# A change to a kernel

A Trainium2 kernel in raw Bass. Each change is traced through the code before it is run; then its result is given, and at the end why.

## The inputs

From the reference program:

~~~python
D_MODEL = 1024
BATCH = 1
SEQ = 512
DEPTH = 1
MLA_HEADS = 8
MLA_Q_LORA = 256
MLA_KV_LORA = 128
MLA_NOPE = 64
MLA_ROPE = 32
MLA_V = 64
MLA_QK = MLA_NOPE + MLA_ROPE
MLA_WIDTH = MLA_HEADS * MLA_V
ROPE_THETA = 10000.0
FOX_HEADS = 8
FOX_HEAD_DIM = 64
FOX_WIDTH = FOX_HEADS * FOX_HEAD_DIM
Q_BLOCK = 128
IN_SPLIT_SIZES = (MLA_Q_LORA, MLA_KV_LORA, MLA_ROPE, FOX_WIDTH, FOX_WIDTH, FOX_WIDTH, FOX_HEADS, D_MODEL, D_MODEL)
IN_COLS = MLA_Q_LORA + MLA_KV_LORA + MLA_ROPE + 3 * FOX_WIDTH + FOX_HEADS + 2 * D_MODEL
N_EXPERTS = 64
N_GROUPS = 8
TOPK_GROUPS = 4
TOP_K = 6
D_EXPERT = 256
D_SHARED = 256
ROUTED_SCALE = 2.5
EXPERT_BLOCK = 128
N_MOD = 6
NORM_EPS = 1e-6
NEG_INF = -1e30
HEAD_DIM = 64
H_NSA = 4
H_DIL = 6
H_SB = 6
DIL_PAIRS = ((128, 1), (512, 4), (2048, 16))
N_DIL_GROUPS = len(DIL_PAIRS)
H_PER_DIL = H_DIL // N_DIL_GROUPS
CMP_LEN = 32
CMP_STRIDE = 16
CMP_HIDDEN = 128
SEL_BLOCK = 64
SEL_TOPK = 16
WIN_NSA = 512
D_FF = 4 * D_MODEL
RMS_EPS = 1e-6
def setup_inputs(seed=0):
    out = dict(first_inputs(seed))
    for name, value in second_inputs(seed + 1).items():
        if name != "x":
            out[name + "_2"] = value
    return out
def setup_inputs(seed=0):
    import zlib
    import numpy as np
    out = dict(_drawn_inputs(seed))
    spreads = {}
    factors = {'g_mix_norm': 3.141,
     'g_q_lat': 8.0,
     'g_kv_lat': 6.682,
     'norm_mix_2': 4.624,
     'norm_mlp_2': 3.387,
     'qk_gain_nsa_2': 8.0,
     'qk_gain_dil_2': 8.0,
     'cmp_pe_2': 2.871}
    for name, (base, spread) in spreads.items():
        noise = np.random.default_rng([zlib.crc32(name.encode()), seed]).standard_normal(out[name].shape)
        drawn = base * np.exp(spread * noise) if base else spread * noise
        out[name] = jnp.asarray(drawn.astype(out[name].dtype))
    for name, factor in factors.items():
        out[name] = (out[name] * factor).astype(out[name].dtype)
    return out
~~~

## The kernel

This version passes the check below. Parts that the changes do not touch are left out, as marked.

~~~python
from contextlib import ExitStack, contextmanager
import concourse.bass as bass
from concourse import mybir
F32 = mybir.dt.float32
F32R = mybir.dt.float32r
BF16 = mybir.dt.bfloat16
I32 = mybir.dt.int32
U32 = mybir.dt.uint32
ACT = mybir.ActivationFunctionType
ALU = mybir.AluOpType
AX = mybir.AxisListType
P = 128
S = 512
NT = S // P
D = 1024
KD = D // P
# ... lines 17 to 23 left out
E = 64
NG = 8
TOPG = 4
TOPK = 6
F = 256
BLOCKS = S * TOPK // P + E
# ... lines 30 to 38 left out
        self.eng, self.sem, self.base, self.n = eng, sem, 0, 0
# ... lines 40 to 45 left out
        self.nc, self.ctx, self.stage_sems = nc, ctx, []
    def sem(self, name):
        self.stage_sems.append(self.nc.alloc_semaphore(name))
        return self.stage_sems[-1]
# ... lines 50 to 56 left out
    def sb(self, name, shape, dt=F32, ctx=None):
        return (ctx or self.ctx).enter_context(self.nc.sbuf_tensor(name, shape, dt))
# ... lines 59 to 62 left out
def split_product(nc, out, left, right, start, stop):
    for i, (a, b) in enumerate(((0, 0), (0, 1), (1, 0))):
        mm = nc.tensor.matmul(out, left[a], right[b], start=start and i == 0, stop=stop and i == 2)
    return mm
def low_part(nc, dst, x, high):
    return nc.vector.tensor_tensor(dst, x, high.bitcast(F32), ALU.subtract)
class SplitWeights:
    def __init__(self, g, name, ctx, kt=4):
        self.nc = g.nc
        self.raw = g.sb(name + "_raw", [P, 2, kt, 512], ctx=ctx)
        self.parts = g.sb(name + "_parts", [P, 2, 2, kt, 512], F32R, ctx=ctx)
        self.s_raw = [g.sem(f"{name}_loaded{i}") for i in range(2)]
        self.s_high = g.sem(name + "_high_ready")
        self.s_low = g.sem(name + "_low_ready")
    def load(self, eng, src, base, u, width=512):
# ... lines 78 to 80 left out
    def high(self, act, base, u, s_used, per_slab, width=512):
        act.wait_ge(self.s_raw[u % 2], 8 * base + 16 * (u // 2) + 16)
        at_least(act, s_used, per_slab * base, per_slab * (u - 1))
        self.nc.scalar.copy(self.parts[:, u % 2, 0, :, 0:width], self.raw[:, u % 2, :, 0:width]).then_inc(self.s_high, 1)
    def low(self, dve, base, u, s_used, per_slab, width=512):
        dve.wait_ge(self.s_high, base + u + 1)
        at_least(dve, s_used, per_slab * base, per_slab * (u - 1))
        low_part(self.nc, self.parts[:, u % 2, 1, :, 0:width], self.raw[:, u % 2, :, 0:width],
                 self.parts[:, u % 2, 0, :, 0:width]).then_inc(self.s_low, 1)
# ... lines 90 to 109 left out
        s_ps = g.sem("mod_psum_ready")
        s_dve = g.sem("setup_dve_steps")
        wmod = io["w_mod"][0].rearrange("(k p) n -> p k n", p=P)
        block = st.enter_context(nc.Block())
# ... lines 114 to 157 left out
        self.g, self.io, self.name, self.slabs = g, io, name, range(first, first + 2 * D, 512)
# ... lines 159 to 165 left out
        link = Chain(pool, self.s_acc)
        slabs = self.slabs
        def fetch(i):
            pool.dma_start(self.w[:, i % 2], wmod[:, :, slabs[i]:slabs[i] + 512]).then_inc(self.s_w[i % 2], 16)
# ... lines 170 to 185 left out
        s_ps = g.sem("mod_rest_ready")
        block = st.enter_context(nc.Block())
# ... lines 188 to 202 left out
def norm_stage(g, name, gain, hT, scale=None, shift=None, h_dram=None, out_x=None):
# ... lines 204 to 214 left out
        s_hi = g.sem(name + "_high_ready")
        s_out = g.sem(name + "_h_stored")
        s_dve = g.sem(name + "_dve_steps")
        block = st.enter_context(nc.Block())
# ... lines 219 to 279 left out
        s_st = g.sem(name + "_stored")
        block = st.enter_context(nc.Block())
# ... lines 282 to 311 left out
        s_hi = g.sem(name + "_high_ready")
        block = st.enter_context(nc.Block())
# ... lines 314 to 329 left out
def project1_stage(g, io, hT, t1):
# ... lines 331 to 334 left out
    with g.stage() as st:
# ... lines 336 to 342 left out
        s_ps = g.sem("proj1_ready")
        s_act = g.sem("proj1_act_evacuated")
        s_dve = g.sem("proj1_dve_evacuated")
        s_st = g.sem("fox_qk_stored")
# ... lines 347 to 349 left out
        def done(s, t):
            who = owner(s, t)
            count = sum(owner(a, b) == who for a in range(n) for b in range(NT) if (a, b) <= (s, t))
            return (s_act if who == "act" else s_dve), count
        def evacuate(copy, s, t):
            src = g.ps[:, (s % 2) * 4 + t, :]
# ... lines 356 to 366 left out
        block = st.enter_context(nc.Block())
        @block.sync
        def _(sp):
            for s, (_, c, width) in enumerate(slabs):
                for half in range(2):
                    w.load(sp, w_in[:, 4 * half:4 * half + 4, c:c + width], 0, 2 * s + half, width)
                if s in (3, 4):
                    for eng_done in (done(s - 2, 1), done(s - 2, 3)):
                        sp.wait_ge(*eng_done)
                    dst = (t1["fq_dram"], t1["fk_dram"])[s - 3].rearrange("(t p) s -> p t s", p=P)
# ... lines 377 to 444 left out
def latent_stage(g, io, t1):
    nc = g.nc
    lat, rope = t1["lat"], t1["rope"]
    with g.stage() as st:
# ... lines 449 to 456 left out
        s_ld = g.sem("latent_loads")
# ... lines 458 to 467 left out
        s_st = g.sem("kpe_and_forget_stored")
# ... lines 469 to 474 left out
        block = st.enter_context(nc.Block())
# ... lines 476 to 552 left out
def up_stage(g, io, t1):
    nc = g.nc
    MLA_SCALE = 96 ** -0.5
    with g.stage() as st:
# ... lines 557 to 565 left out
        s_ps = g.sem("up_ready")
# ... lines 567 to 570 left out
        s_st = g.sem("up_stored")
# ... lines 572 to 574 left out
        block = st.enter_context(nc.Block())
# ... lines 576 to 649 left out
def fetch_heads(g, eng, heads, q, kk, q_parts, k_parts, s_qk, s_s):
    def fetch(head, j):
        for dst, parts in ((q, q_parts), (kk, k_parts)):
            r = 0
            for src, n, row in parts:
                eng.dma_start(dst[r:r + n, j, :], src[bass.ds(row(head), n), :]).then_inc(s_qk[j], 16)
                r += n
# ... lines 657 to 662 left out
def attention_stage(g, name, heads, q_parts, k_parts, v, out, mask, stats=None, beside=None):
# ... lines 664 to 666 left out
    with g.stage() as st:
# ... lines 668 to 685 left out
        block = st.enter_context(nc.Block())
# ... lines 687 to 694 left out
        def _(pe):
            def body(i, base, drain):
                for u in range(8):
                    j, t = u // 4, u % 4
                    n = (t + 1) * P
                    if not drain:
# ... lines 701 to 704 left out
                        mk, first = mask(i, t)
# ... lines 706 to 717 left out
                    if (at := lagging(base, u, LV, drain)) is not None:
# ... lines 719 to 727 left out
        def _(act):
            def body(i, base, drain):
                for u in range(8):
# ... lines 731 to 737 left out
                    if (at := lagging(base, u, LT, drain)) is not None:
# ... lines 739 to 746 left out
        def _(dve):
            def body(i, base, drain):
                for u in range(8):
# ... lines 750 to 753 left out
                    if (at := lagging(base, u, LV, drain)) is not None:
                        a, head = at[0], 2 * i + at[0] // 4 - 2 * at[1]
                        at_least(dve, s_p, base, u - LV + 1)
                        nc.vector.reciprocal(rl[:, a:a + 1], stats[:, 1, bass.ds(8 * i + u - LV, 1)]).then_inc(s_rl, 1)
# ... lines 758 to 762 left out
def merge_stage(g, io, oT, gates, merged):
    nc = g.nc
    with g.stage() as st:
        w = SplitWeights(g, "wo", st)
        part = g.sb("merge_part", [P, 2, 2, 512], ctx=st)
        s_ps = g.sem("merge_ready")
        s_ev = g.sem("merge_evacuated")
        s_dve = g.sem("merge_dve_steps")
        block = st.enter_context(nc.Block())
        @block.sync
        def _(sp):
            for q in range(4):
                n, j = q // 2, q % 2
                src = io[("w_o_mla", "w_o_fox")[j]][0].rearrange("(k p) n -> p k n", p=P)
# ... lines 777 to 794 left out
        def _(dve):
# ... lines 796 to 798 left out
            for n in range(2):
                for t in range(NT):
# ... lines 801 to 808 left out
                    nc.vector.tensor_tensor(merged[:, t, n * 512:n * 512 + 512], part[:, t % 2, 0, :],
                                            part[:, t % 2, 1, :], ALU.add).then_inc(s_ev, 1)
                if n == 0:
                    w.low(dve, 0, 3, s_ps, NT)
def add_product_stage(g, name, colsT, w_dram, kt, gate=None):
# ... lines 814 to 816 left out
    with g.stage() as st:
        w = SplitWeights(g, name + "_w", st, kh)
        part = g.sb(name + "_part", [P, 4, 512], ctx=st)
        s_ps = g.sem(name + "_ready")
        s_dve = g.sem(name + "_dve_steps")
        block = st.enter_context(nc.Block())
# ... lines 823 to 843 left out
        def _(dve):
# ... lines 845 to 847 left out
            for n in range(2):
                for t in range(NT):
                    xs = g.x[:, t, n * 512:n * 512 + 512]
# ... lines 851 to 857 left out
def dump(g, dst, src, nm):
    nc = g.nc
    with g.stage() as st:
        s_out = g.sem(nm)
        block = st.enter_context(nc.Block())
        @block.sync
        def _(sp):
            sp.dma_start(dst, src).then_inc(s_out, 16)
            sp.wait_ge(s_out, 16)
def block1_mixer(g, io, dbg):
    nc = g.nc
    with ExitStack() as a:
# ... lines 870 to 875 left out
        with ExitStack() as b:
            t1["v_fox"] = g.sb("v_fox", [P, NT, HW], ctx=b)
            t1["v_mla"] = g.sb("v_mla", [P, NT, HW], ctx=b)
            with ExitStack() as c:
# ... lines 880 to 882 left out
                with ExitStack() as d:
                    hT = g.sb("h1T", [P, 2, KD, S], F32R, ctx=d)
# ... lines 885 to 893 left out
            attention_stage(g, "mla", H1, [(qn, NOPE, lambda h: h * NOPE), (qp, ROPE, lambda h: h * ROPE)],
                            [(kn, NOPE, lambda h: h * NOPE), (kpe, ROPE, lambda h: h * 0)],
                            lambda b, h: t1["v_mla"][:, b, bass.ds(h * DH, DH)],
                            lambda t, h: o[:, t, bass.ds(h * DH, DH)], causal, beside=ModRest(g, io, "modw_second", 2 * D))
            fqa2, fka2 = fqa.rearrange("h r s -> (h r) s"), fka.rearrange("h r s -> (h r) s")
            attention_stage(g, "fox", H1, [(fq, DH, lambda h: h * DH), (fqa2, 2, lambda h: h * 2)],
                            [(fk, DH, lambda h: h * DH), (fka2, 2, lambda h: h * 2)],
                            lambda b, h: t1["v_fox"][:, b, bass.ds(h * DH, DH)],
                            lambda t, h: o[:, t, bass.ds(h * DH + HW, DH)], causal,
# ... lines 903 to 906 left out
            oT = g.sb("o1T", [P, 2, KD, S], F32R, ctx=b)
            turn_parts_stage(g, "o1turn", o, 2 * HW, oT)
            merged = o
# ... lines 910 to 916 stand in the diff
        wp = g.sb("sh_w_parts", [P, 3, 2, 2 * D], F32R, ctx=st)
# ... lines 918 to 923 stand in the diff
        s_ps = g.sem("shared_ready")
        s_sg = g.sem("shared_sigmoid")
        s_h = g.sem("shared_hidden_ready")
        s_dve = g.sem("shared_dve_steps")
        block = st.enter_context(nc.Block())
        @block.sync
        def _(sp):
            for i, key in enumerate(("w_sh_gate", "w_sh_up", "w_sh_down")):
                sp.dma_start(w[:, i, :].rearrange("p (k n) -> p k n", k=(KD, KD, 2)[i]),
                             io[key][0].rearrange("(k p) n -> p k n", p=P)).then_inc(s_w[i], 16)
        @block.tensor
        def _(pe):
            for m in range(4):
                pe.wait_ge(s_hi, m // 2 + 1)
                pe.wait_ge(s_lo, m // 2 + 1)
# ... lines 939 to 943 left out
            pe.wait_ge(s_hi, 3)
            pe.wait_ge(s_lo, 3)
            pe.wait_ge(s_h, 2)
            for c in range(8):
                t, n = c // 2, c % 2
                for k in range(2):
                    col = k * D + n * 512
                    mm = split_product(nc, g.ps[:, c, :], parts_of(hidp, k, t * P, t * P + P),
# ... lines 952 to 954 left out
        def _(act):
            for i in range(3):
                act.wait_ge(s_w[i], 16)
                nc.scalar.copy(wp[:, i, 0, :], w[:, i, :]).then_inc(s_hi, 1)
# ... lines 959 to 967 stand in the diff
            for i in range(3):
                dve.wait_ge(s_hi, i + 1)
                low_part(nc, wp[:, i, 1, :], w[:, i, :], wp[:, i, 0, :]).then_inc(s_lo, 1)
            for m in range(2):
                dve.wait_ge(s_sg, m + 1)
                link(nc.vector.tensor_tensor(sg[:, m, :], g.ps[:, m, :], sg[:, m, :], ALU.mult))
                dve.wait_ge(s_ps, m + 3)
# ... lines 975 to 983 stand in the diff
        w = g.sb("wrouter", [P, KD, E], ctx=st)
        wp = g.sb("wrouter_parts", [P, 2, KD, E], F32R, ctx=st)
        br = g.sb("brouter", [P, E], ctx=st)
        sc = g.sb("scores", [P, NT, E], ctx=st)
        ch = g.sb("choice", [P, NT, E], ctx=st)
# ... lines 989 to 997 left out
        A = g.sb("assigned", [P, NT, E], ctx=st)
# ... lines 999 to 1006 left out
        s_ld = g.sem("route_loads")
        s_wp = g.sem("wrouter_parts_ready")
        s_ps = g.sem("route_psum_ready")
# ... lines 1010 to 1019 left out
        block = st.enter_context(nc.Block())
        NB = BLOCKS + 4
        @block.sync
        def _(sp):
            sp.dma_start(w[:], io["w_router"][0].rearrange("(k p) n -> p k n", p=P)).then_inc(s_ld, 16)
            sp.dma_start(br[:], bcast_rows(io["b_router"], E)).then_inc(s_ld, 16)
            sp.dma_start(asg[:], io["const_assignments"]).then_inc(s_ld, 16)
# ... lines 1027 to 1031 left out
            sp.dma_start(r["be_row"][:], r["be_dram"].rearrange("b a -> a b")).then_inc(s_bes, 16)
# ... lines 1033 to 1036 left out
        def _(pool):
            pool.wait_ge(s_dest, 1)
            pool.wait_ge(s_ld, 48)
# ... lines 1040 to 1065 left out
        def _(act):
            for t in range(NT):
                act.wait_ge(s_ps, t + 1)
                nc.scalar.activation(sc[:, t, :], g.ps[:, t, 0:E], ACT.Sigmoid).then_inc(s_sc, 1)
        @block.vector
        def _(dve):
            v = nc.vector
            link = Chain(dve, s_dve)
            dve.wait_ge(s_ld, 48)
            v.tensor_copy(wp[:, 0], w[:]).then_inc(s_wp, 1)
            dve.wait_ge(s_wp, 1)
            low_part(nc, wp[:, 1], w[:], wp[:, 0]).then_inc(s_wp, 1)
# ... lines 1078 to 1115 left out
                link(v.tensor_reduce(r["gate"][:, t, :], tmp[:], AX.X, ALU.add))
                link(v.tensor_reduce(gsum[:, 0, t:t + 1], r["gate"][:, t, :], AX.X, ALU.add))
                link(v.reciprocal(gsum[:, 1, t:t + 1], gsum[:, 0, t:t + 1]))
                link(v.tensor_scalar(r["gate"][:, t, :], r["gate"][:, t, :], gsum[:, 1, t:t + 1], ROUTED_SCALE,
                                     ALU.mult, ALU.mult))
# ... lines 1121 to 1133 left out
            v.tensor_copy(r["n_col"][:], cnt[:, 2, E - 1:E]).then_inc(s_dest, 1)
# ... lines 1135 to 1137 left out
            v.tensor_copy(r["be_col"][:], be[:, E:E + 1]).then_inc(s_be, 1)
# ... lines 1139 to 1146 left out
def expert_stage(g, io, r):
    nc = g.nc
    UNROLL = 4
# ... lines 1150 to 1159 stand in the diff
        xT = g.sb("xgT", [P, 2, 2, KD, P], F32R, ctx=st)
        sg = g.sb("exp_sig", [P, F], ctx=st)
# ... lines 1162 to 1173 stand in the diff
        s_zero = g.sem("row_buffers_zeroed")
        s_x = [g.sem(f"rows_gathered{i}") for i in range(2)]
# ... lines 1176 to 1198 stand in the diff
            with eng.Fori(1, STEPS // UNROLL) as i:
                for u in range(UNROLL):
                    body(UNROLL * i + u, u, False, i)
        def used_steps(eng, step, tail):
            used = used_blocks(eng)
            def body(b, u, first, i):
                if first:
                    step(b, u, True, 0, True)
                    return
                with eng.If(b + 1 < used):
# ... lines 1209 to 1241 stand in the diff
            def rows_to_move(b):
                middle = pool.value_load(r["row_asg_cols"][P // 2:P // 2 + 1, bass.ds(b, 1)], min_val=0,
                                         max_val=TOPK * S + (BLOCKS + 4) * P)
                with pool.If(middle < TOPK * S):
                    yield P
                with pool.If(middle >= TOPK * S):
                    yield P // 2
            def gather(b, u, first):
                if not (first and u < 2):
                    pool.wait_ge(s_xt, b - 1)
                nc.gpsimd.tensor_copy(idx[:, u % 2:u % 2 + 1], r["row_tok"][:, bass.ds(b, 1)]).then_inc(s_i, 1)
                pool.wait_ge(s_i, b + 1)
                pool.sem_inc(s_seen, 1)
                for n in rows_to_move(b):
                    pool.indirect_dma_start(xg[0:n, u % 2, :], None, r["h"],
# ... lines 1257 to 1264 stand in the diff
                for n in rows_to_move(b - 4):
                    pool.indirect_dma_start(r["y"], bass.IndirectOffsetOnAxis(ap=oidx[0:n, u % 2:u % 2 + 1], axis=0),
                                            y[0:n, u % 2, :], None, bounds_check=TOPK * S - 1,
                                            oob_is_err=False).then_inc(s_st[u % 2], 16)
            def body(b, u, first, i):
                if first:
                    gather(b, u, True)
                    return
                with pool.If(b < used + 4):
                    scatter(b, u)
                with pool.If(b < used):
                    gather(b, u, False)
            nc.gpsimd.memset(xg[:], 0.0).then_inc(s_zero, 1)
            pool.wait_ge(s_zero, 1)
            steps(pool, body)
            pool.wait_ge(s_st[0], ((used + 1) >> 1) * 16)
            pool.wait_ge(s_st[1], (used >> 1) * 16)
        @block.tensor
        def _(pe):
            def turn_rows(b, u, i, start):
                pe.wait_ge(s_x[u % 2], 32 * i + 16 * (u // 2) + 16)
                if not start:
                    pe.wait_ge(s_xh, b)
                    pe.wait_ge(s_xl, b)
                for k in range(KD):
                    tr = nc.tensor.transpose(g.ps[:, k // 4, (k % 4) * P:(k % 4) * P + P],
# ... lines 1291 to 1315 stand in the diff
                pe.wait_ge(s_xh, b + 1)
# ... lines 1317 to 1324 stand in the diff
                    down(b, u, first)
                pe.wait_ge(s_h, b + 1)
                for k in range(2):
# ... lines 1328 to 1371 stand in the diff
                nc.scalar.copy(hT[:, u % 2, 0], g.ps[:, 4, 0:2 * P].rearrange("p (k q) -> p k q", k=2)).then_inc(s_hh, 1)
# ... lines 1373 to 1407 stand in the diff
                    dve.wait_ge(s_ht, b)
                nc.vector.tensor_tensor(h[:], bank[:, 0:F], sg[:], ALU.mult).then_inc(s_g, 1)
                dve.wait_ge(s_g, b + 1)
# ... lines 1411 to 1428 stand in the diff
        s_gain = g.sem("final_gain_loaded")
        s_y = [[g.sem(f"y_loaded{i}{h}") for h in range(2)] for i in range(3)]
        s_used = g.sem("y_added")
# ... lines 1432 to 1437 left out
        block = st.enter_context(nc.Block())
        @block.sync
        def _(sp):
            for t in range(NT):
                if t >= 3:
                    sp.wait_ge(s_used, TOPK * (t - 2))
                for h in range(2):
                    sp.dma_start(yk[:, t % 3, 3 * h:3 * h + 3, :], rows[:, t, 3 * h:3 * h + 3, :]).then_inc(s_y[t % 3][h], 16)
                if t == 0:
                    sp.dma_start(gain_sb[:], bcast_rows(gain, D)).then_inc(s_gain, 16)
# ... lines 1448 to 1455 left out
        def _(dve):
            link = Chain(dve, s_dve)
            v = nc.vector
            for t in range(NT + 1):
                if t < NT:
                    for k in range(TOPK):
# ... lines 1462 to 1469 stand in the diff
                                    ALU.mult, ALU.add).then_inc(s_ms, 1)
                if t < NT:
                    dve.wait_ge(s_used, TOPK * t + TOPK)
                    link(v.tensor_tensor(acc[:, t, :], acc[:, t, :], gate_f, ALU.mult))
                    v.tensor_tensor(g.x[:, t, :], g.x[:, t, :], acc[:, t, :], ALU.add).then_inc(s_x, 1)
# ... lines 1475 to 1480 left out
def moe(g, io, dbg):
    with ExitStack() as a:
        r = {"row_asg": g.dram("row_assignments", [(BLOCKS + 4) * P, 1], I32), "be_dram": g.dram("be_d", [BLOCKS + 4, 1], I32),
             "n_dram": g.dram("n_d", [1, 1], I32), "h": g.dram("h2_rows", [S, D]),
             "y": g.dram("y_rows", [TOPK * S, D]),
             "be_row": g.sb("be_row", [1, BLOCKS + 4], I32, ctx=a), "be_col": g.sb("be_col", [P, 1], I32, ctx=a),
             "n_col": g.sb("n_col", [P, 1], I32, ctx=a), "gate": g.sb("gate6", [P, NT, TOPK], ctx=a),
# ... lines 1488 to 1502 stand in the diff
    groups = [(c, min(512, W2 - c)) for c in range(0, W2, 512)]
    with g.stage() as st:
        w = SplitWeights(g, "win2", st)
        s_ps = g.sem("proj2_ready")
        s_act = g.sem("proj2_act_evacuated")
        s_dve = g.sem("proj2_dve_evacuated")
        block = st.enter_context(nc.Block())
        n = len(groups)
        @block.sync
        def _(sp):
            for s, (c, width) in enumerate(groups):
# ... lines 1514 to 1530 left out
        def _(act):
            for s in range(-1, n):
# ... lines 1533 to 1535 left out
                for t in range(2 if s >= 0 else 0):
                    c, width = groups[s]
                    act.wait_ge(s_ps, 8 * s + 4 + t + 1)
                    nc.scalar.copy(p2[:, t, c:c + width], g.ps[:, (s % 2) * 4 + t, 0:width]).then_inc(s_act, 1)
# ... lines 1540 to 1551 left out
def heads2_stage(g, io, p2, qk, gates):
# ... lines 1553 to 1556 left out
    with g.stage() as st:
# ... lines 1558 to 1560 left out
        s_ld = g.sem("head_gains_loaded")
# ... lines 1562 to 1564 left out
        block = st.enter_context(nc.Block())
        @block.sync
        def _(sp):
            for i, row in enumerate((io["qk_gain_nsa_2"][0, 0:1], io["qk_gain_nsa_2"][0, 2:3], io["qk_gain_nsa_2"][0, 3:4],
                                     io["qk_gain_dil_2"][0, 0:1], io["qk_gain_dil_2"][0, 1:2])):
                sp.dma_start(gn[:, i, :], bcast_rows(row, DH)).then_inc(s_ld, 16)
# ... lines 1571 to 1579 left out
        def _(dve):
# ... lines 1581 to 1588 left out
            dve.wait_ge(s_ld, 80)
# ... lines 1590 to 1602 left out
def compressed_stage(g, io, kvT, qT, o_c):
    nc = g.nc
    N = N_CMP
    L = 32
    with g.stage() as st:
# ... lines 1608 to 1614 left out
        gain = g.sb("kc_gain", [N, DH], ctx=st)
# ... lines 1616 to 1642 left out
        block = st.enter_context(nc.Block())
        @block.sync
        def _(sp):
# ... lines 1646 to 1650 left out
            sp.dma_start(gain[:], io["qk_gain_nsa_2"][0, 1:2].broadcast_to([N, DH])).then_inc(s_w, 16)
# ... lines 1652 to 1686 left out
        def _(act):
# ... lines 1688 to 1693 left out
            for b in range(4):
                act.wait_ge(s_t, b + 1)
                nc.scalar.copy(pT[:, 4 * b:4 * b + 4, :], g.ps[0:N, b, :].rearrange("p (i q) -> p i q", q=P)).then_inc(s_tc, 1)
        @block.vector
        def _(dve):
# ... lines 1699 to 1701 left out
            src = kvT.rearrange("p (n b) -> p b n", b=16)
# ... lines 1703 to 1743 left out
def stick_stage(g, heads, q_parts, k_parts, v, out, mask):
    nc = g.nc
    LT, LV = 3, 5
    with g.stage() as st:
# ... lines 1748 to 1770 left out
        block = st.enter_context(nc.Block())
# ... lines 1772 to 1775 left out
        def _(pe):
            def body(i, base, drain):
                for u in range(8):
                    j, t = u // 4, u % 4
                    n = (t + 1) * P
                    if not drain:
# ... lines 1782 to 1785 left out
                        mk, first = mask(i, t)
# ... lines 1787 to 1861 left out
def gather_heads_stage(g, o_c, o_nsa, o_dil, stats, gates, cat):
    nc = g.nc
    with g.stage() as st:
# ... lines 1865 to 1872 left out
        block = st.enter_context(nc.Block())
# ... lines 1874 to 1879 left out
        def _(dve):
# ... lines 1881 to 1905 left out
            for t in range(NT):
                for h in range(2):
                    dst = cat[:, t, 256 + h * DH:256 + h * DH + DH]
# ... lines 1909 to 1921 left out
        s_ps = g.sem("mlp_up_ready")
        s_re = g.sem("relu_ready")
        s_sq = g.sem("square_ready")
        block = st.enter_context(nc.Block())
# ... lines 1926 to 1984 left out
def mlp_down_stage(g, io, u, out):
# ... lines 1986 to 1988 left out
    with g.stage() as st:
# ... lines 1990 to 1993 left out
        s_ps = g.sem("mlp_down_ready")
# ... lines 1995 to 1997 left out
        block = st.enter_context(nc.Block())
# ... lines 1999 to 2040 left out
        def _(dve):
# ... lines 2042 to 2049 left out
            for n in range(2):
                for t in range(NT):
                    dve.wait_ge(s_ps, 16 * TURNS - 8 + 4 * n + t + 1)
                    xs = g.x[:, t, n * 512:n * 512 + 512]
# ... lines 2054 to 2109 left out
def build(nc, io, out, dbg={}, upto=9):
    with ExitStack() as ctx:
        g = Ctx(nc, ctx)
        g.ps = ctx.enter_context(nc.psum_tensor("ps", [P, 8, 512], F32))
# ... lines 2114 to 2123 left out
            g.mod = g.sb("mod", [P, 6 * D], ctx=b1)
# ... lines 2125 to 2170 left out
    arrays, io = {}, {}
# ... lines 2172 to 2174 left out
        io[name] = nc.dram_tensor(f"in_{name}", a.shape, mybir.dt.from_np(a.dtype), kind="ExternalInput").ap()
# ... lines 2176 to 2179 left out
~~~

## The check

Each version is built for the chip and then run in the instruction-level simulator with its race detector on. The run must end, and the outputs must be finite and agree with the reference within bounds. A version can fail by a data race, a semaphore race, a deadlock, NaN or inf, wrong values, a read of memory that it has not written, or a refusal by the build. The simulator fills memory that was never written with NaN and refuses most reads of bytes that still belong to an earlier tile.

## Change 1, to the kernel above

~~~diff
--- before.py
+++ after.py
@@ -910,7 +910,7 @@
             merge_stage(g, io, oT, gates, merged)
             turn_parts_stage(g, "mergeturn", merged, D, oT)
             add_product_stage(g, "out1", oT, io["w_out"][0], KD, gate=g.mod[:, 2 * D:3 * D])
-def shared_stage(g, io, hT, acc):
+def shared_stage(g, io, hT, gate_f):
     nc = g.nc
     with g.stage() as st:
         w = g.sb("sh_w", [P, 3, 2 * D], ctx=st)
@@ -918,6 +918,7 @@
         sg = g.sb("sh_sig", [P, 2, S], ctx=st)
         hid = g.sb("sh_hid", [P, 2, S], ctx=st)
         hidp = g.sb("sh_hid_parts", [P, 2, 2, S], F32R, ctx=st)
+        part = g.sb("sh_gated", [P, 2, 512], ctx=st)
         s_w = [g.sem(f"shared_weights_loaded{i}") for i in range(3)]
         s_hi = g.sem("shared_high_ready")
         s_lo = g.sem("shared_low_ready")
@@ -959,9 +960,6 @@
             for m in range(2):
                 act.wait_ge(s_ps, m + 1)
                 nc.scalar.activation(sg[:, m, :], g.ps[:, m, :], ACT.Sigmoid).then_inc(s_sg, 1)
-            for c in range(0, 8, 2):
-                act.wait_ge(s_ps, 5 + c)
-                nc.scalar.copy(acc[:, c // 2, 0:512], g.ps[:, c, :])
         @block.vector
         def _(dve):
             link = Chain(dve, s_dve)
@@ -975,9 +973,12 @@
                 link(nc.vector.tensor_tensor(hid[:, m, :], g.ps[:, 2 + m, :], sg[:, m, :], ALU.mult))
                 link(nc.vector.tensor_copy(hidp[:, 0, m, :], hid[:, m, :]))
                 low_part(nc, hidp[:, 1, m, :], hid[:, m, :], hidp[:, 0, m, :]).then_inc(s_h, 1)
-            for c in range(1, 8, 2):
+            for c in range(8):
+                n = c % 2 * 512
+                xs = g.x[:, c // 2, n:n + 512]
                 dve.wait_ge(s_ps, 5 + c)
-                nc.vector.tensor_copy(acc[:, c // 2, 512:1024], g.ps[:, c, :])
+                link(nc.vector.tensor_tensor(part[:, c % 2, :], g.ps[:, c, :], gate_f[:, n:n + 512], ALU.mult))
+                nc.vector.tensor_tensor(xs, part[:, c % 2, :], xs, ALU.add)
 def route_stage(g, io, hT, r):
     nc = g.nc
     with g.stage() as st:
@@ -1150,10 +1151,8 @@
     STEPS = BLOCKS + 4
     KH = KD // 2
     with g.stage() as st:
-        wgu = g.sb("wgu", [P, 2, KD, 2 * F], ctx=st)
-        wd = g.sb("wd", [P, 2, 2, D], ctx=st)
-        wgup = g.sb("wgu_parts", [P, 2, KD, 2 * F], F32R, ctx=st)
-        wdp = g.sb("wd_parts", [P, 2, 2, D], F32R, ctx=st)
+        raw = g.sb("exp_raw", [P, 2, 3, 2048], ctx=st)
+        parts = g.sb("exp_parts", [P, 4, 2, 2048], F32R, ctx=st)
         idx = g.sb("row_index", [P, 2], I32, ctx=st)
         oidx = g.sb("out_index", [P, 2], U32, ctx=st)
         xg = g.sb("xg", [P, 2, D], ctx=st)
@@ -1162,12 +1161,10 @@
         h = g.sb("exp_h", [P, F], ctx=st)
         hT = g.sb("exp_hT", [P, 2, 2, 2, P], F32R, ctx=st)
         y = g.sb("exp_y", [P, 2, D], ctx=st)
-        s_wgu = [g.sem(f"expert_gate_up_loaded{i}") for i in range(2)]
-        s_wd = [g.sem(f"expert_down_loaded{i}") for i in range(2)]
-        s_hg = g.sem("gate_up_high_ready")
-        s_lg = g.sem("gate_up_low_ready")
-        s_hd = g.sem("down_high_ready")
-        s_ld = g.sem("down_low_ready")
+        s_raw = [[g.sem(f"expert_{n}_loaded{i}") for i in range(2)] for n in ("first_half", "second_half", "down")]
+        s_hi = [g.sem(f"{n}_high_ready") for n in ("first_half", "second_half", "down")]
+        s_lo = [g.sem(f"{n}_low_ready") for n in ("first_half", "second_half", "down")]
+        s_piece = g.sem("pieces_multiplied")
         s_i = g.sem("row_index_ready")
         s_oi = g.sem("out_index_ready")
         s_seen = g.sem("index_seen")
@@ -1176,23 +1173,25 @@
         s_xt = g.sem("rows_turned")
         s_xh = g.sem("rows_turned_high_ready")
         s_xl = g.sem("rows_turned_low_ready")
-        s_half = g.sem("gate_up_half_done")
-        s_gu = g.sem("gate_up_done")
         s_sg = g.sem("expert_sigmoid_ready")
         s_g = g.sem("expert_gate_ready")
         s_h = g.sem("expert_hidden_ready")
         s_ht = g.sem("hidden_turned")
         s_hh = g.sem("hidden_turned_high_ready")
         s_hl = g.sem("hidden_turned_low_ready")
-        s_dn = g.sem("down_done")
-        s_ya = g.sem("y_act_copied")
-        s_yd = g.sem("y_dve_copied")
+        s_y = g.sem("y_copied")
         s_st = [g.sem(f"y_stored{i}") for i in range(2)]
-        wg_d = io["w_exp_gate"][0].rearrange("e (p k) f -> e p k f", p=P)
-        wu_d = io["w_exp_up"][0].rearrange("e (p k) f -> e p k f", p=P)
-        wd_d = io["w_exp_down"][0].rearrange("e (p k) n -> e p k n", p=P)
-        halves = [slice(0, KH), slice(KH, KD)]
-        block = st.enter_context(nc.Block())
+        wg_d = io["w_exp_gate"][0].rearrange("e (p k) f -> e p (k f)", p=P)
+        wu_d = io["w_exp_up"][0].rearrange("e (p k) f -> e p (k f)", p=P)
+        wd_d = io["w_exp_down"][0].rearrange("e (p k) n -> e p (k n)", p=P)
+        A, B, C = 0, 1, 2
+        block = st.enter_context(nc.Block())
+        def place(kind, u):
+            return (3 * u + (0, 1, 5)[kind]) % 4
+        def done(kind, b, first, u):
+            if first and u == 0:
+                return (1, 2, 5)[kind]
+            return 3 * b + (0, 1, 5)[kind]
         def steps(eng, body):
             for u in range(UNROLL):
                 body(u, u, True, 0)
@@ -1209,33 +1208,46 @@
                     step(b, u, False, i, True)
                 with eng.If(b + 1 == used):
                     step(b, u, False, i, False)
-                with eng.If(b == used):
-                    tail(b, u, False, i)
+                if tail:
+                    with eng.If(b == used):
+                        tail(b, u, False, i)
             steps(eng, body)
         def used_blocks(eng):
             return eng.value_load(r["n_col"][0:1, 0:1], min_val=24, max_val=BLOCKS)
+        def rhs_of(piece, k):
+            return [parts[:, piece, a, k * 512:k * 512 + 512] for a in range(2)]
         @block.sync
         def _(sp):
             used = used_blocks(sp)
-            def fetch(b, u, wait):
+            def gate_up(b, u, wait):
+                e = sp.value_load(r["be_row"][0:1, bass.ds(b, 1)], min_val=0, max_val=E - 1)
+                for half in range(2):
+                    if wait:
+                        sp.wait_ge(s_hi[half], b - 1)
+                        sp.wait_ge(s_lo[half], b - 1)
+                    for j, src in enumerate((wg_d, wu_d)):
+                        sp.dma_start(raw[:, u % 2, half, 1024 * j:1024 * j + 1024],
+                                     src[bass.ds(e, 1), :, 1024 * half:1024 * half + 1024].rearrange("a p n -> p (a n)")
+                                     ).then_inc(s_raw[half][u % 2], 16)
+            def down(b, u, wait):
                 e = sp.value_load(r["be_row"][0:1, bass.ds(b, 1)], min_val=0, max_val=E - 1)
                 if wait:
-                    sp.wait_ge(s_hg, 2 * b - 2)
-                    sp.wait_ge(s_lg, 2 * b - 2)
-                s = u % 2
-                sp.dma_start(wgu[:, s, :, 0:F], wg_d[bass.ds(e, 1)].rearrange("a p k f -> p (a k) f")).then_inc(s_wgu[s], 16)
-                sp.dma_start(wgu[:, s, :, F:2 * F], wu_d[bass.ds(e, 1)].rearrange("a p k f -> p (a k) f")).then_inc(s_wgu[s], 16)
-                if wait:
-                    sp.wait_ge(s_hd, b - 1)
-                    sp.wait_ge(s_ld, b - 1)
-                sp.dma_start(wd[:, s], wd_d[bass.ds(e, 1)].rearrange("a p k n -> p (a k) n")).then_inc(s_wd[s], 16)
+                    sp.wait_ge(s_hi[C], b - 1)
+                    sp.wait_ge(s_lo[C], b - 1)
+                sp.dma_start(raw[:, u % 2, C, :], wd_d[bass.ds(e, 1)].rearrange("a p n -> p (a n)")).then_inc(s_raw[C][u % 2], 16)
             def body(b, u, first, i):
                 if first:
-                    fetch(b, u, u >= 2)
+                    gate_up(b, u, u >= 2)
+                    if u:
+                        down(b - 1, u - 1, u >= 3)
                     return
-                with sp.If(b < used):
-                    fetch(b, u, True)
+                with sp.If(b < used + 1):
+                    gate_up(b, u, True)
+                    down(b - 1, u - 1, True)
             steps(sp, body)
+            for half in range(2):
+                sp.wait_ge(s_raw[half][0], ((used + 2) >> 1) * 32)
+                sp.wait_ge(s_raw[half][1], ((used + 1) >> 1) * 32)
         @block.gpsimd
         def _(pool):
             used = used_blocks(pool)
@@ -1257,8 +1269,7 @@
                                             bass.IndirectOffsetOnAxis(ap=idx[0:n, u % 2:u % 2 + 1], axis=0),
                                             bounds_check=S - 1, oob_is_err=False).then_inc(s_x[u % 2], 16)
             def scatter(b, u):
-                pool.wait_ge(s_ya, b - 3)
-                pool.wait_ge(s_yd, b - 3)
+                pool.wait_ge(s_y, b - 3)
                 nc.gpsimd.tensor_copy(oidx[:, u % 2:u % 2 + 1], r["row_asg_cols"][:, bass.ds(b - 4, 1)]).then_inc(s_oi, 1)
                 pool.wait_ge(s_oi, b - 3)
                 pool.sem_inc(s_seen, 1)
@@ -1291,25 +1302,24 @@
                                              xg[:, u % 2, k::KD], g.ident[:])
                 tr.then_inc(s_xt, 1)
             def gate_up(b, u, half):
-                pe.wait_ge(s_hg, 2 * b + half + 1)
-                pe.wait_ge(s_lg, 2 * b + half + 1)
-                for k in range(KH * half, KH * half + KH):
-                    mm = split_product(nc, g.ps[:, 2 + u % 2, :], [xT[:, u % 2, a, k, :] for a in range(2)],
-                                       [wgup[:, a, k, :] for a in range(2)], k == 0, k == KD - 1)
-                return mm
+                pe.wait_ge(s_hi[half], b + 1)
+                pe.wait_ge(s_lo[half], b + 1)
+                for k in range(KH):
+                    mm = split_product(nc, g.ps[:, 2 + u % 2, :], [xT[:, u % 2, a, KH * half + k, :] for a in range(2)],
+                                       rhs_of(place(half, u), k), half == 0 and k == 0, half == 1 and k == KH - 1)
+                mm.then_inc(s_piece, 1)
             def down(b, u, first, i=0):
-                pe.wait_ge(s_hd, b)
-                pe.wait_ge(s_ld, b)
+                pe.wait_ge(s_hi[C], b)
+                pe.wait_ge(s_lo[C], b)
                 pe.wait_ge(s_hh, b)
                 pe.wait_ge(s_hl, b)
                 if not (first and u == 1):
-                    pe.wait_ge(s_ya, b - 1)
-                    pe.wait_ge(s_yd, b - 1)
+                    pe.wait_ge(s_y, b - 1)
                 for n in range(2):
                     for k in range(2):
                         mm = split_product(nc, g.ps[:, 5 + n, :], [hT[:, (u - 1) % 2, a, k, :] for a in range(2)],
-                                           [wdp[:, a, k, n * 512:n * 512 + 512] for a in range(2)], k == 0, k == 1)
-                mm.then_inc(s_dn, 1)
+                                           rhs_of(place(C, u - 1), 2 * k + n), k == 0, k == 1)
+                mm.then_inc(s_piece, 1)
             def step(b, u, first, i, more):
                 if first and u == 0:
                     turn_rows(0, 0, 0, True)
@@ -1317,8 +1327,8 @@
                 pe.wait_ge(s_xl, b + 1)
                 if not (first and u < 2):
                     pe.wait_ge(s_h, b - 1)
-                gate_up(b, u, 0).then_inc(s_half, 1)
-                gate_up(b, u, 1).then_inc(s_gu, 1)
+                gate_up(b, u, 0)
+                gate_up(b, u, 1)
                 if more:
                     turn_rows(b + 1, u + 1, i, False)
                 if not (first and u == 0):
@@ -1328,44 +1338,49 @@
                     tr = nc.tensor.transpose(g.ps[:, 4, k * P:k * P + P], h[:, k::2], g.ident[:])
                 tr.then_inc(s_ht, 1)
             used_steps(pe, step, down)
+        def free_place(eng, kind, b, first, u):
+            if kind == C:
+                eng.wait_ge(s_piece, done(B, b, first, u))
+            elif kind == B and not (first and u == 0):
+                eng.wait_ge(s_piece, done(A, b - 1, first, u - 1))
+            elif kind == A and not (first and u < 3):
+                eng.wait_ge(s_piece, done(C, b - 3, first, u - 3))
         @block.scalar
         def _(act):
-            def high_gate_up(b, u, i, half, start=False):
-                act.wait_ge(s_wgu[u % 2], 64 * i + 32 * (u // 2) + 32)
-                if not start:
-                    act.wait_ge((s_half, s_gu)[half], b)
-                k = halves[half]
-                nc.scalar.copy(wgup[:, 0, k, :], wgu[:, u % 2, k, :]).then_inc(s_hg, 1)
-            def high_down(b, u, i, start):
-                act.wait_ge(s_wd[u % 2], 32 * i + 16 * (u // 2) + 16)
-                if not start:
-                    act.wait_ge(s_dn, b)
-                nc.scalar.copy(wdp[:, 0], wd[:, u % 2]).then_inc(s_hd, 1)
+            def high(kind, b, u, first, i):
+                act.wait_ge(s_raw[kind][u % 2], (64, 64, 32)[kind] * i + (32, 32, 16)[kind] * (u // 2 + 1))
+                free_place(act, kind, b, first, u)
+                dst = parts[:, place(kind, u), 0, :]
+                src = raw[:, u % 2, kind, :]
+                if kind != C:
+                    dst = dst.rearrange("p (k j f) -> p j k f", k=KH, j=2)
+                    src = src.rearrange("p (j k f) -> p j k f", j=2, k=KH)
+                nc.scalar.copy(dst, src).then_inc(s_hi[kind], 1)
             def high_rows(b, u):
                 act.wait_ge(s_xt, b + 1)
                 nc.scalar.copy(xT[:, u % 2, 0], g.ps[:, 0:2, :].rearrange("p b (k q) -> p (b k) q", k=4)).then_inc(s_xh, 1)
             def copy_y(b, u, first, i):
                 o = (u - 1) % 2
-                act.wait_ge(s_dn, b)
+                act.wait_ge(s_piece, done(C, b - 1, first, u - 1))
                 if not (first and u < 3):
                     act.wait_ge(s_st[o], 32 * i + 16 * ((u - 3) // 2) + 16)
-                nc.scalar.copy(y[:, o, 0:512], g.ps[:, 5, :]).then_inc(s_ya, 1)
+                nc.scalar.copy(y[:, o, :], g.ps[:, 5:7, :].rearrange("p b n -> p (b n)")).then_inc(s_y, 1)
             def step(b, u, first, i, more):
                 start = first and u == 0
                 if start:
-                    high_gate_up(0, 0, 0, 0, True)
+                    high(A, 0, 0, True, 0)
                     high_rows(0, 0)
-                    high_gate_up(0, 0, 0, 1, True)
+                    high(B, 0, 0, True, 0)
                 if more:
-                    high_gate_up(b + 1, u + 1, i, 0)
-                act.wait_ge(s_gu, b + 1)
+                    high(A, b + 1, u + 1, first, i)
+                    high(B, b + 1, u + 1, first, i)
+                act.wait_ge(s_piece, done(B, b, first, u))
                 if not start:
                     act.wait_ge(s_g, b)
                 nc.scalar.activation(sg[:], g.ps[:, 2 + u % 2, 0:F], ACT.Sigmoid).then_inc(s_sg, 1)
                 if more:
                     high_rows(b + 1, u + 1)
-                    high_gate_up(b + 1, u + 1, i, 1)
-                high_down(b, u, i, start)
+                high(C, b, u, first, i)
                 if not start:
                     copy_y(b, u, first, i)
                 act.wait_ge(s_ht, b + 1)
@@ -1373,35 +1388,29 @@
             used_steps(act, step, copy_y)
         @block.vector
         def _(dve):
-            def low_gate_up(b, u, half, start=False):
-                dve.wait_ge(s_hg, 2 * b + half + 1)
-                if not start:
-                    dve.wait_ge((s_half, s_gu)[half], b)
-                k = halves[half]
-                low_part(nc, wgup[:, 1, k, :], wgu[:, u % 2, k, :], wgup[:, 0, k, :]).then_inc(s_lg, 1)
-            def low_down(b, u, start):
-                dve.wait_ge(s_hd, b + 1)
-                if not start:
-                    dve.wait_ge(s_dn, b)
-                low_part(nc, wdp[:, 1], wd[:, u % 2], wdp[:, 0]).then_inc(s_ld, 1)
+            def low(kind, b, u, first):
+                dve.wait_ge(s_hi[kind], b + 1)
+                dst = parts[:, place(kind, u), 1, :]
+                high = parts[:, place(kind, u), 0, :]
+                src = raw[:, u % 2, kind, :]
+                if kind != C:
+                    dst = dst.rearrange("p (k j f) -> p j k f", k=KH, j=2)
+                    high = high.rearrange("p (k j f) -> p j k f", k=KH, j=2)
+                    src = src.rearrange("p (j k f) -> p j k f", j=2, k=KH)
+                low_part(nc, dst, src, high).then_inc(s_lo[kind], 1)
             def low_rows(b, u):
                 dve.wait_ge(s_xh, b + 1)
                 low_part(nc, xT[:, u % 2, 1], g.ps[:, 0:2, :].rearrange("p b (k q) -> p (b k) q", k=4),
                          xT[:, u % 2, 0]).then_inc(s_xl, 1)
-            def copy_y(b, u, first, i):
-                o = (u - 1) % 2
-                dve.wait_ge(s_dn, b)
-                if not (first and u < 3):
-                    dve.wait_ge(s_st[o], 32 * i + 16 * ((u - 3) // 2) + 16)
-                nc.vector.tensor_copy(y[:, o, 512:1024], g.ps[:, 6, :]).then_inc(s_yd, 1)
             def step(b, u, first, i, more):
                 start = first and u == 0
                 if start:
-                    low_gate_up(0, 0, 0, True)
+                    low(A, 0, 0, True)
                     low_rows(0, 0)
-                    low_gate_up(0, 0, 1, True)
+                    low(B, 0, 0, True)
                 if more:
-                    low_gate_up(b + 1, u + 1, 0)
+                    low(A, b + 1, u + 1, first)
+                    low(B, b + 1, u + 1, first)
                 bank = g.ps[:, 2 + u % 2, :]
                 dve.wait_ge(s_sg, b + 1)
                 if not start:
@@ -1411,18 +1420,16 @@
                 nc.vector.tensor_tensor(h[:], bank[:, F:2 * F], h[:], ALU.mult).then_inc(s_h, 1)
                 if more:
                     low_rows(b + 1, u + 1)
-                    low_gate_up(b + 1, u + 1, 1)
-                low_down(b, u, start)
-                if not start:
-                    copy_y(b, u, first, i)
+                low(C, b, u, first)
                 dve.wait_ge(s_hh, b + 1)
                 low_part(nc, hT[:, u % 2, 1], g.ps[:, 4, 0:2 * P].rearrange("p (k q) -> p k q", k=2),
                          hT[:, u % 2, 0]).then_inc(s_hl, 1)
-            used_steps(dve, step, copy_y)
-def combine_stage(g, r, acc, gate_f, gain):
+            used_steps(dve, step, None)
+def combine_stage(g, r, gate_f, gain):
     nc = g.nc
     with g.stage() as st:
         yk = g.sb("yk", [P, 3, TOPK, D], ctx=st)
+        acc = g.sb("moe_acc", [P, NT, D], ctx=st)
         junk = g.sb("final_squares", [P, D], ctx=st)
         gain_sb = g.sb("final_gain", [P, D], ctx=st)
         stat = g.sb("final_stat", [P, 4, NT], ctx=st)
@@ -1462,8 +1469,11 @@
                         dve.wait_ge(s_y[t % 3][k // 3], 16 * (t // 3) + 16)
                         if k:
                             dve.wait_ge(s_used, TOPK * t + k)
-                        v.scalar_tensor_tensor(acc[:, t, :], yk[:, t % 3, k, :], r["gate"][:, t, k:k + 1],
-                                               acc[:, t, :], ALU.mult, ALU.add).then_inc(s_used, 1)
+                            v.scalar_tensor_tensor(acc[:, t, :], yk[:, t % 3, k, :], r["gate"][:, t, k:k + 1],
+                                                   acc[:, t, :], ALU.mult, ALU.add).then_inc(s_used, 1)
+                        else:
+                            v.tensor_scalar(acc[:, t, :], yk[:, t % 3, k, :], r["gate"][:, t, k:k + 1], None,
+                                            ALU.mult).then_inc(s_used, 1)
                 if t:
                     dve.wait_ge(s_sq, t)
                     v.tensor_scalar(stat[:, 1, t - 1:t], stat[:, 0, t - 1:t], 1.0 / D, EPS,
@@ -1488,15 +1498,14 @@
              "dest": g.sb("dest6", [P, NT, TOPK], U32, ctx=a),
              "row_asg_cols": g.sb("row_asg_cols", [P, BLOCKS + 4], U32, ctx=a),
              "row_tok": g.sb("row_tok", [P, BLOCKS + 4], I32, ctx=a)}
-        acc = g.sb("moe_acc", [P, NT, D], ctx=a)
         with ExitStack() as b:
             hT = g.sb("h2T", [P, 2, KD, S], F32R, ctx=b)
             norm_stage(g, "ffn1", io["g_ffn_norm"], hT, scale=g.mod[:, 4 * D:5 * D], shift=g.mod[:, 3 * D:4 * D],
                        h_dram=r["h"])
-            shared_stage(g, io, hT, acc)
+            shared_stage(g, io, hT, g.mod[:, 5 * D:6 * D])
             route_stage(g, io, hT, r)
         expert_stage(g, io, r)
-        combine_stage(g, r, acc, g.mod[:, 5 * D:6 * D], io["g_final"].rearrange("(a d) -> a d", a=1))
+        combine_stage(g, r, g.mod[:, 5 * D:6 * D], io["g_final"].rearrange("(a d) -> a d", a=1))
 def project2_stage(g, io, hT, p2):
     nc = g.nc
     w_in = io["w_in_2"][0].rearrange("(k p) n -> p k n", p=P)
~~~

### Trace

1. Hunks in order.
- `shared_stage` takes `gate_f` instead of `acc`.
- New SBUF `part` [P,2,512].
- ScalarE copies of even banks removed, with their `s_ps` waits.
- VectorE reads banks 0–7 through `part[:, c % 2]` and adds into `g.x`.
- Four weight buffers become `raw` [P,2,3,2048] and `parts` [P,4,2,2048].
- New `s_raw[3][2]`, `s_hi[3]`, `s_lo[3]`, `s_piece`.
- `s_half`, `s_gu`, `s_dn` go, `s_y` replaces `s_ya`/`s_yd`; flat DRAM views; `place`, `done`.
- `tail` optional; `rhs_of`; SP `gate_up`/`down` under `b < used + 1`; final `s_raw` waits.
- `scatter` waits on `s_y`.
- Two PE hunks: `gate_up` and `down` read `parts` and increment `s_piece`.
- ScalarE `free_place`, `high`, and `copy_y` over banks 5–6.
- VectorE `low`; its `copy_y` and tail removed.
- `acc` local to `combine_stage`, k = 0 overwrites.
- `moe` call sites.

2. Space per partition. Old weights: 32 + 16 + 32 + 16 = 96 KiB, plus `acc` 16 KiB alive throughout. New: `raw` 48 KiB + `parts` 64 KiB = 112 KiB, with no `acc`. The expert stage total is unchanged. The shared stage gains 4 KiB and loses 16.

3. Shared stage. Trip c waits `s_ps >= 5 + c`, the thresholds the two removed loops used, and reads bank c while PE writes later banks. One input is in PSUM, which is legal. The add reads `part` after `link(...)`. Can trip 2 overwrite `part[:, 0]` while trip 0's add reads it? The add has no increment; the linked multiply of trip 1 stands between them. The body of `Chain` is left out, so this remains a possibility only. The sum is x + gate_f·shared, and later + gate_f·routed, equal to the old formula.

4. Combine. At k = 0 `tensor_scalar` writes `acc[:, t, :]` and increments `s_used`; k = 1 waits `TOPK * t + 1` before reading. `acc` is written before any read, and each t still gives six increments.

5. Layouts. `raw[:, s, half]` holds gate columns `1024*half` onward at j = 0 and up at j = 1, so `(j k f)` with k = 4·half…4·half+3. The destination `(k j f)` puts gate and up of one k at `k*512`, which `rhs_of(piece, k)` reads against `xT[..., KH*half + k]`. For down, `(k n)` gives offset 1024k + 512n = 512·(2k + n), matching `2 * k + n`. The patterns have three free dimensions.

6. Order of `s_piece` on PE. Step 0: A0 = 1, B0 = 2, no `down`. Step 1: A1 = 3, B1 = 4, C0 = 5. Step 2: A2 = 6, B2 = 7, C1 = 8. For b ≥ 1, A_b = 3b and B_b = 3b + 1; C_b = 3b + 5, because C_b follows A and B of block b + 1. `done` reproduces these, with the special case (1, 2, 5) for block 0. The Trainium skill, "TensorE: Matmul & The Clock Gate", states that matmuls end in program order, so one increment on the last matmul covers the piece.

7. Places. A0 0, B0 1, C0 1; A1 3, B1 0, C1 0; A2 2, B2 3, C2 3; A3 1, B3 2, C3 2; the period 4 equals `UNROLL`. Does each write wait for the previous user? C_b shares with B_b and waits `done(B, b)`. B1 takes place 0 from A0 and waits `done(A, 0, True, 0)` = 1. A3 takes place 1 from C0 and waits 5. A4 takes place 0 from C1 and waits 8. A1 and A2 find empty places. VectorE's `low` lost its own waits, but `dve.wait_ge(s_hi[kind], b + 1)` follows ScalarE's `free_place`. VectorE's earlier read of the old high part is covered too, since PE waited on `s_lo` before the counted piece.

8. Loads. Block 4 in slot 0 is the third load: 3·32 = 96, and `high(A, 4, 4, True, 0)` waits 32·(2 + 1) = 96. Block 9 (i = 2, u = 1) is the fifth in slot 1: 160 = 64·2 + 32. For C it is 80 = 32·2 + 16. SP reuses a slot after `s_hi` and `s_lo` reach `b - 1`, so only the two DMAs of one load are in flight on a semaphore. Blocks 0…used are fetched, so slot 0 receives `(used + 2) >> 1` loads and slot 1 `(used + 1) >> 1`, as the final waits state. New is the read of `be_row[used]` at b = used; the lines that compute that entry are left out.

9. A cycle in steady state? ScalarE step b first waits for C_{b−2} = 3b − 1, made in PE step b − 1, which needs `s_hi[C] >= b - 1` and `s_y >= b - 2` from ScalarE step b − 2. Then `high(B, b + 1)` waits for A_b, whose parts, `s_xh` and `s_xl` come from step b − 1. `copy_y(b)` waits for C_{b−1} in PE step b, needing `s_lo[C]`, `s_hh`, `s_hl` ≥ b from step b − 1 and `turn_rows(b + 1)`, which needs `s_xh`/`s_xl` ≥ b + 1, already given. Every wait points backwards, for example b = 10: 29, 30, 31, 32.

10. `copy_y` reads banks 5–6 as one contiguous run of 1024 after C_{b−1}; the next `down` waits `s_y >= b - 1`. `y[:, o]` is guarded by the unchanged `s_st` wait.

11. The last trips, with used = 30. Step b = 29 runs with `more` false: A29 = 87, B29 = 88, C28 = 89, and ScalarE's `copy_y` waits 3·28 + 5 = 89, which is met. At b = 30 only the tail runs: `used_steps(pe, step, down)` gives `down(30, ...)`, whose inputs were made in step 29, and its `mm.then_inc(s_piece, 1)` brings the count to 90. No A30 or B30 is multiplied, since `step` runs only under `b + 1 < used` or `b + 1 == used`. ScalarE's tail is `copy_y(30, u, False, i)`:
`act.wait_ge(s_piece, done(C, b - 1, first, u - 1))` = 3·29 + 5 = 92.
Does anything supply the two missing increments? Only PE's `gate_up` and `down` increment `s_piece`, three per block, 3·used in all, and the wait asks for 3·used + 2. The extra fetch of block `used` on SP touches only `s_raw`. The tail is always reached: used lies in 24…88 and b runs to 91. ScalarE stops here for every value of `used`.

12. Consequence. `s_y` ends at used − 1. `scatter` at b = used + 3 waits `s_y >= b - 3` = used, so GpSimd stops as well, before its final `s_st` waits, and the stage never ends.

13. Weighing. The unmet wait of step 11 is certain on every schedule and rests on printed lines. Two earlier places rest on lines left out: the reuse of `part` in step 3 and the entry `be_row[used]` in step 8. Either would be met first if faulty, but neither is shown to be. The forecast is a deadlock in the tail of `expert_stage`, with ScalarE waiting for `s_piece` to reach 3·used + 2 while it stands at 3·used.

Verdict before the run: it deadlocks (chance of passing: 2 in 100).

### Result

The version deadlocked.

~~~text
DeadlockException: Deadlock detected!
simulate(): machine quiescent with 5 timeline(s) still parked — deadlock:
  The program has branches, so an instruction said to be still to come may never run.
  Core 0: ACT is stuck at I-14741 (FusedRegOps, just before kernel.py:1367): pieces_multiplied (Sem112) is 192 and must be >= 194. PE I-6589 (Matmult, kernel.py:65) would have added 1, but PE has gone past it and it hasn't run.
  Core 0: SP is stuck at I-7800 (EventSemaphore): barrier_Pool_Activation_PE_DVE_SP_release (Sem97) is 0 and must be >= 1. PL I-7803 (EventSemaphore, just before kernel.py:54) would add 4, but comes 39 instructions after I-14717, where PL is stuck; 33 more instructions would add to it.
  Core 0: DVE is stuck at I-7798 (EventSemaphore): barrier_Pool_Activation_PE_DVE_SP_release (Sem97) is 0 and must be >= 1. PL I-7803 (EventSemaphore, just before kernel.py:54) would add 4, but comes 39 instructions after I-14717, where PL is stuck; 33 more instructions would add to it.
  Core 0: PL is stuck at I-14717 (FusedRegOps, just before kernel.py:1273): y_copied (Sem128) is 63 and must be >= 64. ACT I-7235 (TensorCopy, kernel.py:1367) adds 1 on each pass of its loop, and ACT is stuck in that loop at I-14741; 11 more instructions would add to it.
  Core 0: PE is stuck at I-7796 (EventSemaphore): barrier_Pool_Activation_PE_DVE_SP_release (Sem97) is 0 and must be >= 1. PL I-7803 (EventSemaphore, just before kernel.py:54) would add 4, but comes 39 instructions after I-14717, where PL is stuck; 33 more instructions would add to it.
~~~

## Trying a fix

Step 11 of the trace found this fault. ACT's `copy_y` tail needs `pieces_multiplied` at 194 and it stands at 192, which is 3·64 + 2 against 3·64 for 64 used blocks. PL, stuck on `y_copied` at 63, follows from it. The tail needs its own count, `3 * b`.

~~~diff
--- before.py
+++ after.py
@@ -1360,7 +1360,7 @@
                 act.wait_ge(s_xt, b + 1)
                 nc.scalar.copy(xT[:, u % 2, 0], g.ps[:, 0:2, :].rearrange("p b (k q) -> p (b k) q", k=4)).then_inc(s_xh, 1)
-            def copy_y(b, u, first, i):
+            def copy_y(b, u, first, i, last=True):
                 o = (u - 1) % 2
-                act.wait_ge(s_piece, done(C, b - 1, first, u - 1))
+                act.wait_ge(s_piece, 3 * b if last else done(C, b - 1, first, u - 1))
                 if not (first and u < 3):
                     act.wait_ge(s_st[o], 32 * i + 16 * ((u - 3) // 2) + 16)
@@ -1383,5 +1383,5 @@
                 high(C, b, u, first, i)
                 if not start:
-                    copy_y(b, u, first, i)
+                    copy_y(b, u, first, i, False)
                 act.wait_ge(s_ht, b + 1)
                 nc.scalar.copy(hT[:, u % 2, 0], g.ps[:, 4, 0:2 * P].rearrange("p (k q) -> p k q", k=2)).then_inc(s_hh, 1)
~~~

The tail runs only at b = used, where the last `down` raises `s_piece` to exactly 3·used, so the wait is met and still covers banks 5 and 6. Ordinary steps keep 3b + 2, since the next block's A and B precede their `down`. `s_y` then reaches used and frees the last scatter. No space or increment changes. The risk left is `combine_stage`, whose new `acc` has not yet run, and the final values. Chance of passing: 90 in 100.

The patched version passed the check.

The run confirms that with 64 used blocks the tail's wait is met, the last scatter is released, and `combine_stage` with its new `acc` runs to outputs within bounds; the patched version was not run on a chip. The patch cures the fault: the tail still waits for the last `down` before reading banks 5 and 6. It gives up no overlap and no part of the change, and no other printed place needs the same repair.

## Why change 1 failed

The rule comes from the code: `done(C, b)` = 3b + 5 holds only while `gate_up` runs twice for block b + 1 before the `down` of block b. PE's tail is `down` alone, so the formula overshoots there. Before the change, `copy_y` waited with `act.wait_ge(s_dn, b)`, a count of `down` alone, which the tail did reach.

A chip would hang too (not run): no instruction supplies the two missing increments, and the Trainium skill, "Debugging Trainium Hangs", lists unsatisfiable semaphore waits as a cause of hangs.

The trace in hindsight. Step 11 decided it, and step 12 foresaw the stop of GpSimd; both hold.

Steps 3 and 8 rested on left-out lines: the body of `Chain` for the reuse of `part`, and the entry `be_row[used]`. Neither stopped the first run. The patched version keeps both unchanged and passed, so the checker accepts them on these inputs, which settles nothing about the chip.

To carry over. When several per-stage semaphores are merged into one counter with a closed-form threshold, count the increments of the last trip and of the tail branch separately, since work skipped there before the awaited piece makes the steady-state formula overshoot the count that is reached.
